# A change to a kernel

A Trainium2 kernel in raw Bass. Each change is traced through the code before it is run; then its result is given, and at the end why.

## The inputs

From the reference program:

~~~python
D_MODEL = 1024
BATCH = 1
SEQ = 256
DEPTH = 1
CHUNK = 64
EPS = 1e-6
D_CONV = D_MODEL
CONV_K = 31
SSM_EXPAND = 2
D_INNER = SSM_EXPAND * D_MODEL
SSM_HEADDIM = 64
SSM_HEADS = D_INNER // SSM_HEADDIM
SSM_GROUPS = 4
SSM_HPG = SSM_HEADS // SSM_GROUPS
SSM_STATE = 128
SSM_CONV_K = 4
N_BRANCHES = 2
IN_GLU = 2 * D_CONV
IN_Z = D_INNER
IN_XBC = D_INNER + 2 * SSM_GROUPS * SSM_STATE
IN_DT = SSM_HEADS
IN_GATE = N_BRANCHES * D_MODEL
D_IN_PROJ = IN_GLU + IN_Z + IN_XBC + IN_DT + IN_GATE
MOE_GROUPS = 8
MOE_EXPERTS_PER_GROUP = 8
N_EXPERTS = MOE_GROUPS * MOE_EXPERTS_PER_GROUP
MOE_TOP_K = 2
D_FF_EXPERT = D_MODEL // 2
MOE_BLOCK = 128
DEPTH_2 = 2
MLA_HEADS = 8
MLA_NOPE = 64
MLA_ROPE = 32
MLA_QK = MLA_NOPE + MLA_ROPE
MLA_V = 64
MLA_Q_RANK = 384
MLA_KV_RANK = 256
ROPE_BASE = 10000.0
Q_BLOCK = 128
GLA_HEADS = 4
GLA_DK = 64
GLA_DV = 128
GLA_GATE_RANK = 16
GLA_TAU = 16.0
GLA_CHUNK = 64
S5_CH = 512
S5_GROUP = 16
S5_GROUPS = S5_CH // S5_GROUP
S5_STATE = 64
def setup_inputs(seed=0):
    out = dict(first_inputs(seed))
    for name, value in second_inputs(seed + 1).items():
        if name != "x":
            out[name + "_2"] = value
    return out
def setup_inputs(seed=0):
    import zlib
    import numpy as np
    out = dict(_drawn_inputs(seed))
    spreads = {}
    factors = {'norm1_g': 7.474,
     'cv_dw_b': 8.0,
     'cv_ln_g': 8.0,
     'cv_ln_b': 8.0,
     'ssm_conv_b': 8.0,
     'd_skip': 99.575,
     'ssm_norm_g': 8.0,
     'b_grp': 8.0,
     'b_er': 7.026,
     'norm1_g_2': 2.864,
     'mla_q_norm_g_2': 8.0,
     'mla_kv_norm_g_2': 8.0,
     'mla_q_head_g_2': 8.0,
     'mla_k_head_g_2': 8.0,
     'gla_b_gate_2': 2.951,
     'gla_out_g_2': 5.898,
     's5_lam_re_2': 64.0,
     's5_lam_im_2': 16.573,
     's5_b_re_2': 31.744,
     's5_b_im_2': 31.768,
     's5_c_re_2': 32.36,
     's5_c_im_2': 32.544,
     's5_log_dt_2': 21.202,
     's5_b_glu_2': 58.622,
     'gate_b_2': 8.0,
     'norm2_g_2': 4.143}
    for name, (base, spread) in spreads.items():
        noise = np.random.default_rng([zlib.crc32(name.encode()), seed]).standard_normal(out[name].shape)
        drawn = base * np.exp(spread * noise) if base else spread * noise
        out[name] = jnp.asarray(drawn.astype(out[name].dtype))
    for name, factor in factors.items():
        out[name] = (out[name] * factor).astype(out[name].dtype)
    return out
~~~

## The kernel

This version passes the check below. Parts that the changes do not touch are left out, as marked.

~~~python
from contextlib import ExitStack
import numpy as np
import concourse.bass as bass
from concourse import mybir
F32 = mybir.dt.float32
I32 = mybir.dt.int32
U32 = mybir.dt.uint32
F32R = mybir.dt.float32r
ALU = mybir.AluOpType
ACT = mybir.ActivationFunctionType
AX = mybir.AxisListType
D = 1024
T = 256
# ... lines 14 to 20 left out
NEXP = 64
# ... lines 22 to 33 left out
CONST = [("ident", 128), ("ones", 128), ("amask", 128), ("lmask", 128), ("before", 128), ("iota", 256), ("upto", 64),
# ... lines 35 to 45 left out
    "mm_pt": ("mm_x", 24), "mm_q": ("x_turned", 8),
    "angle": ("ada_row", 12), "eb": ("exp", 32), "exped": ("ln1p", 1), "gate_ln": ("n1", 8), "gelu": ("silu_c", 1), "glu": ("sg", 8),
    "groot": ("uc_high", 8), "gsq": ("xa", 24), "head_root": ("xt", 24), "mg_high": ("yc_high", 8), "n_high": ("z_high", 8), "hid_high": ("zg", 32),
    "at": ("centred", 8), "bc": ("col", 1), "branch": ("conv", 24), "demodulated": ("decay", 32), "fraction": ("dt", 1), "gate_in": ("gt", 4),
    "gqk": ("mod", 12), "h_mid": ("mu", 1), "h_out": ("n1_scaled", 8), "head_sum": ("pads", 2), "hid_low": ("rest", 1), "hid_sq": ("taps", 8),
    "inner": ("ut", 8), "ket": ("uc_low", 8), "latent": ("uc_unit", 8), "mg": ("weighed", 32), "mg_low": ("xdt", 8), "n_low": ("y", 16),
    "n_mid": ("yc", 8), "neg_max": ("yc_low", 8), "oa": ("yz", 16), "ob": ("z_low", 8), "oc": ("zn", 16), "outer": ("eps", 2),
}
class Line:
    def __init__(self, e, sem):
        self.e, self.sem, self.count, self.last = e, sem, {}, None
    def after(self, *results):
        for r in results:
            self.e.wait_ge(*r)
        if not results and self.last is not None:
            self.e.wait_ge(*self.last)
            self.last = None
        return self.e
    def done(self, ins, sem=None):
        sem = self.sem if sem is None else sem
        n = self.count[sem.name] = self.count.get(sem.name, 0) + 1
        ins.then_inc(sem, 1)
        self.last = (sem, n)
        return self.last
class Ring:
    def __init__(self, e, banks, named, emptied):
        self.e, self.banks, self.open, self.named, self.emptied = e, list(banks), set(), named, emptied
    def take(self, name):
        b = next(b for b in self.banks if b not in self.open)
        self.banks.remove(b)
# ... lines 76 to 81 stand in the diff
    def until(self, b, sem, n):
        self.open.discard(b)
        self.emptied[b] = (sem, n)
class Kernel:
    def __init__(self, nc, ctx, a, out):
        self.nc, self.ctx, self.a, self.out = nc, ctx, a, out
        self.sems = {}
        self.pb = [ctx.enter_context(nc.psum_tensor(f"pb{i}", [128, 512], F32)) for i in range(8)]
        self.h = self.sb("h", [128, NK, T])
        po, pn = offsets(PAR)
        co, cn = offsets(CONST)
        ro, rn = offsets(ROWS)
        self.par_t, self.const_t, self.rows_t = self.sb("par", [128, pn]), self.sb("const", [128, cn]), self.sb("rows", [128, rn])
        self.par = lambda name: self.par_t[:, po[name][0]:po[name][0] + po[name][1]]
        self.con = lambda name: self.const_t[:, co[name][0]:co[name][0] + co[name][1]]
        self.row = lambda name: self.rows_t[:, ro[name][0]:ro[name][0] + ro[name][1]]
        self.mod = self.sb("mod", [128, 48])
        self.gain = self.sb("gain", [128, 16])
        self.misc = self.sb("misc", [128, 256])
        self.tab = self.sb("tab", [128, NMORE + 4], I32)
        with ExitStack() as first:
            self.ring = first.enter_context(nc.sbuf_tensor("ring", [128, NSLOT, 4096], F32))
            self.ar = first.enter_context(nc.sbuf_tensor("ar", [128, 93, 256], F32))
        self.sb("raw", [128, 2, 4096])
        self.parts = self.sb("parts", [128, 4, 4096], F32R)
        self.act = self.sb("act", [128, 80, 256], F32R)
        self.eps = self.misc[:, 0:1]
        self.quarter = self.misc[:, 2:3]
        self.sc = self.misc[:, 8:16]
        self.held, self.bank = {}, {}
# ... lines 112 to 130 left out
        dst = self.ring[0:shape[0], i, 0:n]
        return dst.rearrange("p (k n) -> p k n", k=shape[1]) if len(shape) == 3 else dst
    def turn(self, e, out, x, n=128):
        return e.transpose(out, x, self.con("ident")[0:n, 0:n])
    def group(self, e, out, pairs):
        for i, (l, r) in enumerate(pairs):
            ins = e.matmul(out, l, r, start=(i == 0), stop=(i == len(pairs) - 1))
        return ins
def w_tile(w, k0, k1, c0, c1):
    return w[128 * k0:128 * k1, c0:c1].rearrange("(k p) n -> p k n", p=128)
SQ = {"n1": 0, "y": 8, "ln": 24, "h": 32, "moe": 40, "in0": 48, "cq0": 56, "ckv0": 59, "mid0": 61, "in1": 69, "cq1": 77, "ckv1": 80,
      "mid1": 82}
ROOT = {"n1": 0, "y": 1, "ln": 5, "h": 6, "moe": 7, "in0": 8, "cq0": 9, "ckv0": 10, "mid0": 11, "in1": 12, "cq1": 13, "ckv1": 14, "mid1": 15}
SUMS = 7
def square(k, o, x, g):
    if g >= 2:
        o.e.wait_ge(*k.at("squared_sum", g - 1))
    o.done(o.after().activation(k.tiles(85 + g % 2, 1)[:, 0, :], x, ACT.Square), k.s("square"))
def square_sum(k, e, g, r, first, last):
    e.wait_ge(*k.at("square", g + 1))
    if first and r:
        e.wait_ge(*k.at("root", r))
    e.matmul(k.pb[SUMS][:, 0:T], k.con("ones"), k.tiles(85 + g % 2, 1)[:, 0, :], start=first, stop=last).then_inc(k.s("squared_sum"), 1)
def root(k, o, r, end, width):
    o.e.wait_ge(*k.at("squared_sum", end))
    if r:
        o.e.wait_ge(*k.at("inverse", r))
    o.done(o.after().activation(k.tiles(87, 1)[:, 0, :], k.pb[SUMS][:, 0:T], ACT.Sqrt, scale=1.0 / width, bias=k.eps), k.s("root"))
def inverse(k, o, r):
# ... lines 160 to 165 stand in the diff
    out = [("ada", blk) for blk in range(4)]
    for blk in range(2):
        out += [("b", blk), ("a", blk)]
    out += [("x", blk) for blk in range(6)] + [("dt", 0)]
    n = 0
    for h in range(34):
        if fills_at(h):
            if n % 4 == 0:
                out.append(("f", n // 4))
            n += 1
        if h % 4 == 0 and h < 32:
            out.append(("ada", 4 + h // 4))
    return out
LOADS = mixer_loads()
TAIL_LOADS = [("cv", 0), ("f", 7), ("cv", 1)] + [("ssm", i) for i in range(4)] + [("mix", i) for i in range(2)]
AFTER.update({f"layer_slot{i}": (f"slot{i}", 16 * len(LOADS[i::4])) for i in range(4)})
AFTER.update({f"ff_raw{i}": (f"raw{i}", 16 * len(TAIL_LOADS[i::2])) for i in range(2)})
TAIL_GROUPS = [4, 8, 10, 12, 14, 16, 20, 24]
def mixer_used(k, what, i):
    name, n = {"ada": ("ada_rows", i + 1), "b": ("mm_b", 4 * i + 4), "a": ("mm_a", 4 * i + 4), "x": ("mm_x", 4 * i + 4),
               "dt": ("mm_dt", 1), "f": ("mm_f", 4 * i + 4)}[what]
    return k.at(name, n)
def mixer_slot(k, e, what, i, shape):
    n = LOADS.index((what, i))
    e.wait_ge(*k.at(f"slot{n % 4}", 16 * (n // 4 + 1)))
    return k.slot(n % 4, shape)
def mixer_sp(k, e):
    a, w_in = k.a, k.a["w_in"]
    e.dma_start(k.par_t[:, :], a["par"]).then_inc(k.s("par"), 16)
    e.dma_start(k.h[:, :, :], a["xT"].rearrange("(k p) n -> p k n", p=128)).then_inc(k.s("x"), 16)
    e.dma_start(k.const_t[:, :], a["const"]).then_inc(k.s("const"), 16)
    for n, (what, i) in enumerate(LOADS):
# ... lines 198 to 200 left out
        wide = 32 if what == "dt" else 512
        w = a["w_ada"] if what == "ada" else w_in
        e.dma_start(k.slot(n % 4, [128, 8, wide]), w_tile(w, 0, 8, c0, c0 + wide)).then_inc(k.s(f"slot{n % 4}"), 16)
# ... lines 204 to 237 left out
        self.ucl, self.uch, self.zl, self.zh = k.act[:, 8:16, :], k.act[:, 72:80, :], k.act[:, 40:56, :], k.act[:, 24:40, :]
        self.yc, self.tmp = k.tiles(16, 8), k.tiles(82, 2)
        self.ycl, self.ych = k.act[:, 16:24, :], k.act[:, 0:8, :]
def halves(k, j, shape):
    n = shape[0] * shape[1]
    return [k.parts[:, 2 - 2 * (j % 2) + i, 0:n].rearrange("p (k n) -> p k n", k=shape[0]) for i in range(2)]
def ada_rows(k, e, ring, blk):
    w = mixer_slot(k, e, "ada", blk, [128, 8, 512])
    b = ring.take(("ada", blk))
    for i in range(2):
        for j in range(4):
            kt = 2 * j + i
            ins = e.matmul(k.pb[b][32 * j:32 * j + 32, :], k.sc[:, kt:kt + 1].to_broadcast([128, 32]), w[:, kt, :], start=(i == 0), stop=(i == 1))
    ins.then_inc(k.s("ada_rows"), 1)
    ring.until(b, *k.at("ada_row", blk + 1))
def ada_columns(k, e, ring, blk):
    b = ring.take(("mod", blk))
    e.wait_ge(*k.at("ada_row", blk + 1))
    for i in range(4):
        ins = e.matmul(k.pb[b][:, i:i + 1], k.scratch(17, 512)[:, 128 * i:128 * i + 128], k.con("first"), start=True, stop=True)
    ins.then_inc(k.s("ada_columns"), 1)
    ring.until(b, *k.at("mod", blk + 1))
def mixer_pe(k, e, emptied):
    m_ = Mix(k)
    n1, uc, xa, z = m_.n1, m_.uc, m_.xa, m_.z
    ring = Ring(e, [0, 1, 2, 3, 4, 5, 6], k.bank, emptied)
    e.wait_ge(*k.at("const", 16))
    for i in range(8):
        square_sum(k, e, i, 0, i == 0, i == 7)
    e.wait_ge(*k.at("silu_c", 1))
# ... lines 268 to 279 stand in the diff
        for i in range(4):
            b, ins = product(("b", 4 * blk + i), w, 128 * i)
            ins.then_inc(k.s("mm_b"), 1)
            ring.until(b, *k.at("sg", 4 * blk + i + 1))
        w = mixer_slot(k, e, "a", blk, [128, 8, 512])
        for i in range(4):
            b, ins = product(("a", 4 * blk + i), w, 128 * i)
            ins.then_inc(k.s("mm_a"), 1)
            ring.until(b, *k.at("ut", 4 * blk + i + 1))
    for blk in range(6):
        w = mixer_slot(k, e, "x", blk, [128, 8, 512])
        for i in range(4):
            b, ins = product(("x", 4 * blk + i), w, 128 * i)
            ins.then_inc(k.s("mm_x"), 1)
            ring.until(b, *k.at("xt", 4 * blk + i + 1))
    b, ins = product(("dt", 0), mixer_slot(k, e, "dt", 0, [128, 8, 32]), 0, 32)
# ... lines 296 to 301 stand in the diff
    ins.then_inc(k.s("dt_turned"), 1)
    ring.until(b, *k.at("col", 1))
    fills = [0]
    sums = []
    def filler():
        n = fills[0]
        if n == 32:
            return
        fills[0] += 1
        if n // 4 == 7:
            e.wait_ge(*k.at("raw1", 16))
            w = k.slot(1, [128, 8, 512])
        elif n % 4 == 0:
            w = mixer_slot(k, e, "f", n // 4, [128, 8, 512])
        else:
            w = k.slot(LOADS.index(("f", n // 4)) % 4, [128, 8, 512])
        b, ins = product(("f", n), w, 128 * (n % 4))
        ins.then_inc(k.s("mm_f"), 1)
        ring.until(b, *k.at("zg", n + 1))
    def prepare(grp):
        bm, cm = xa[:, 16 + grp, :], xa[:, 20 + grp, :]
        b = ring.take(("cb", grp))
        p = k.pb[b]
        e.wait_ge(*k.at("xa", 24))
        e.matmul(p[:, 0:256], bm[:, 0:128], cm, start=True, stop=True)
        e.matmul(p[:, 256:384], bm[:, 128:256], cm[:, 128:256], start=True, stop=True).then_inc(k.s("cb"), 1)
        ring.until(b, *k.at("gt", grp + 1))
        for tt in range(2):
            b = ring.take(("xdt", 2 * grp + tt))
            for m in range(4):
# ... lines 332 to 334 left out
    def decay(h):
# ... lines 336 to 338 left out
        e.matmul(k.pb[b][:, 0:T], k.con("ident")[0:32, h:h + 1].to_broadcast([32, 128]), m_.cs, start=True, stop=True).then_inc(k.s("cs_row"), 1)
# ... lines 340 to 380 left out
    k.group(e, k.pb[b][:, 0:T], [(k.con("ones"), uc[:, m, :]) for m in range(8)]).then_inc(k.s("mean_sum"), 1)
# ... lines 382 to 453 left out
    o.done(o.after().activation(m_.ex, m_.ex, ACT.Exp, scale=-1.0))
    o.done(o.after().activation(m_.ea, k.par("alog")[0:32, :], ACT.Exp))
    o.done(o.after().activation(m_.ex, m_.ex, ACT.Ln, bias=1.0), k.s("ln1p"))
# ... lines 457 to 543 left out
def mixer_ve(k, e, o):
# ... lines 545 to 566 left out
    def run_taps(n):
        for _ in range(min(n, ready[0] - taps[0])):
# ... lines 569 to 600 left out
    for i in range(2):
        s = slice(128 * i, 128 * i + 128)
        o.done(o.after().tensor_tensor_scan(cs[:, s], k.con("ones")[0:32, :], ex[:, s], 0.0, ALU.mult, ALU.add))
# ... lines 604 to 606 left out
    def prepare(grp):
# ... lines 608 to 610 left out
        o.done(e.tensor_tensor(gtb[:, 0:128], p[:, 0:128], k.con("lmask"), ALU.mult))
        o.done(e.tensor_copy(gtb[:, 128:256], p[:, 128:256]))
        o.done(e.tensor_tensor(gtb[:, 256:384], p[:, 256:384], k.con("lmask"), ALU.mult), k.s("gt"))
        for tt in range(2):
# ... lines 615 to 710 left out
class Moe:
    def __init__(self, k):
# ... lines 713 to 718 left out
        self.gm, self.em, self.em2, self.gi, self.ei, self.ei2, self.oh8, self.el, self.el2 = (pair(8) for _ in range(9))
        self.pr = pair(64)
        self.neg, self.ssum, self.gif, self.eif, self.eif2, self.dv, self.ex = (self.new(2) for _ in range(7))
        self.junk = pair(8)
        self.ef, self.wt, self.dst = (pair(2) for _ in range(3))
        self.oh, self.ppr = (self.new(256).rearrange("p (t j n) -> p t j n", t=2, j=2) for _ in range(2))
        self.asg = pair(64)
        self.cnt, self.nb, self.bend, self.bs = (self.new(1)[0:64, :] for _ in range(4))
        self.over, self.cmp, self.dg = self.new(8)[0:64, :], self.new(NMORE)[0:64, :], self.new(64)[0:64, :]
        self.pos, self.far, self.base, self.first = (pair(2) for _ in range(4))
# ... lines 729 to 739 left out
QUADS = NEXP // 4
# ... lines 741 to 746 left out
def in_pair(q):
    return q % 2 if q < QUADS else 0
def all_quads(k, e, quad):
    for q in range(QUADS):
        if q == QUADS - 1:
# ... lines 752 to 754 left out
    in_sections(k, e, quad, count, QUADS)
# ... lines 756 to 758 left out
        e.wait_ge(*k.at("combined", q))
        if q + 1 < NBLK // 4:
            in_sections(k, e, quad, count, q + 1)
def moe_sp(k, e):
    a = k.a
    def used(n):
        q, r, half = n // 24, n % 24 // 8, n % 8 // 4
        return k.at("mm_13", 4 * q + 2 * r + half + 1) if r < 2 else k.at("mm_2", 2 * q + half + 1)
    def quad(q):
        if q == NEAR // 4:
            e.wait_ge(*k.at("table", 2))
        if q >= NEAR // 4:
            xs = [e.value_load(k.tab[0:1, 4 * q - NEAR + j:4 * q - NEAR + j + 1], min_val=0, max_val=NEXP - 1) for j in range(4)]
        for r, name in enumerate(("w1", "w3", "w2")):
            kt = 4 if r < 2 else 2
            for half in range(2):
                for j in range(4):
                    n = 24 * q + 8 * r + 4 * half + j
                    if n >= HALVES:
                        e.wait_ge(*used(n - HALVES))
                    elif n >= 4 and n % 4 == 0:
                        e.wait_ge(*k.at("mm_tail", 20 if n == 4 else 24))
                    w = a[name][4 * q + j:4 * q + j + 1] if q < NEAR // 4 else a[name][bass.ds(xs[j], 1)]
                    src = w.rearrange("a (p k) n -> p (a k) n", p=128)[:, kt * half:kt * half + kt, :]
                    e.dma_start(half_slot(k, n, [128, kt, 2048 // kt]), src).then_inc(k.s(f"expert{n % HALVES}"), 16)
    all_quads(k, e, quad)
def moe_pe(k, e, emptied):
    v = Moe(k)
    emptied[SUMS] = k.at("root", ROOT["h"] + 1)
    ring = Ring(e, [0, 1, 2, SUMS], k.bank, emptied)
# ... lines 789 to 794 stand in the diff
            ins = e.matmul(k.pb[lg[tt]][:, 0:72], v.n2[:, i, 128 * tt:128 * tt + 128], v.wr[:, i, :], start=(i == 0), stop=(i == 7))
    ins.then_inc(k.s("mm_rt"), 1)
    for tt in range(2):
        ring.until(lg[tt], *k.at("lg", tt + 1))
    for tt in range(2):
        for half in range(2):
            b = ring.take(("nt", 2 * tt + half))
            for i in range(4):
                ins = k.turn(e, k.pb[b][:, 128 * i:128 * i + 128], v.n2[:, 4 * half + i, 128 * tt:128 * tt + 128])
            ins.then_inc(k.s("n2_turned"), 1)
# ... lines 805 to 810 stand in the diff
        ring.until(b, *k.at("pos", tt + 1))
    more = ring.take(("count", 0))
    k.group(e, k.pb[more][0:64, 0:1], [(v.asg[:, i, :], ones[:, 0:1]) for i in range(2)]).then_inc(k.s("counted"), 1)
    def count_more(step):
        p = k.pb[more]
        e.wait_ge(*k.at("blocks", step))
        if step == 1:
            k.group(e, p[0:64, 2:3], [(k.con("upto")[0:64, :], v.nb)]).then_inc(k.s("counted"), 1)
        else:
            e.matmul(p[0:1, 4:4 + NMORE], ones[0:64, 0:1], v.cmp, start=True, stop=True)
            e.matmul(p[0:1, 4 + NMORE:5 + NMORE], v.nb, ones[0:64, 0:1], start=True, stop=True)
            e.matmul(p[:, PLACES:PLACES + 64], ones[0:64, :], v.dg, start=True, stop=True).then_inc(k.s("counted"), 1)
            ring.until(more, *k.at("dst", 2))
    def slot(n, shape):
        e.wait_ge(*k.at(f"expert{n % HALVES}", 16 * (n // HALVES + 1)))
        return half_slot(k, n, shape)
    def combine(q):
        i = in_pair(q)
# ... lines 829 to 834 stand in the diff
        for m in range(8):
            ins = e.matmul(moe_sum(k, m), v.yb[i][:, 128 * m:128 * m + 128], v.swt[i], start=(q == 0 and m % 2 == 0), stop=(q == QUADS - 1 and m % 2 == 1))
        ins.then_inc(k.s("moe_summed" if q == QUADS - 1 else "combined"), 1)
# ... lines 838 to 843 stand in the diff
            b = ring.take(("xg", 2 * q + half))
            for m in range(4):
                kt = 4 * half + m
                ins = k.group(e, k.pb[b][:, 128 * m:128 * m + 128], [(v.nt[:, tt, kt:1024:8], v.sel[i][:, tt, :]) for tt in range(2)])
            ins.then_inc(k.s("mm_xg"), 1)
            ring.until(b, *k.at("xg", 2 * q + half + 1))
        if q == 0:
            count_more(1)
        elif q < QUADS:
            combine(q - 1)
        e.wait_ge(*k.at("xg", 2 * q + 2))
        for r in range(2):
            b = ring.take(("h", 2 * q + r))
            for half in range(2):
                w = [slot(24 * q + 8 * r + 4 * half + j, [128, 4, 512]) for j in range(4)]
                for m in range(4):
                    kt = 4 * half + m
                    for j in range(4):
                        ins = e.matmul(k.pb[b][32 * j:32 * j + 32, :], v.xg[i][:, kt, 32 * j:32 * j + 32], w[j][:, m, :], start=(kt == 0), stop=(kt == 7))
                ins.then_inc(k.s("mm_13"), 1)
            if q == 0 and r == 0:
                count_more(2)
            ring.until(b, *k.at("gated" if r else "silu_h", q + 1))
            if r == 0:
                b = ring.take(("swt", q))
                e.wait_ge(*k.at("sw", q + 1))
                for tt in range(2):
                    ins = k.turn(e, k.pb[b][:, 128 * tt:128 * tt + 128], v.sw[i][:, tt, :])
                ins.then_inc(k.s("sw_turned"), 1)
                ring.until(b, *k.at("swt", q + 1))
        b = ring.take(("ht", q))
        e.wait_ge(*k.at("gated", q + 1))
        for m in range(4):
            ins = k.turn(e, k.pb[b][:, 128 * m:128 * m + 128], v.hs[i][:, m:512:4])
        ins.then_inc(k.s("h_turned"), 1)
        ring.until(b, *k.at("ht", q + 1))
# ... lines 880 to 885 stand in the diff
                for c in range(2):
                    for j in range(4):
                        ins = e.matmul(k.pb[yb[c]][32 * j:32 * j + 32, :], v.ht[i][:, kt, 32 * j:32 * j + 32], w[j][:, m, 512 * c:512 * c + 512],
                                       start=(kt == 0), stop=(kt == 3))
            ins.then_inc(k.s("mm_2"), 1)
        ring.until(yb[0], *k.at("y_low", q + 1))
        ring.until(yb[1], *k.at("y_high", q + 1))
        if q >= QUADS:
# ... lines 894 to 901 stand in the diff
    e.wait_ge(*k.at("root", ROOT["moe"]))
    for m in range(8):
        e.wait_ge(*k.at("square", SQ["moe"] + 2 * m + 2))
        e.matmul(k.pb[SUMS][:, :], k.con("ones"), both_squares(k, m).rearrange("p t n -> p (t n)"), start=(m == 0), stop=(m == 7)).then_inc(k.s("squared_sum"), 2)
def moe_ac(k, e, o):
    v = Moe(k)
    root(k, o, ROOT["h"], SQ["moe"], D)
    for i in range(8):
        e.wait_ge(*k.at("n2_scaled", i + 1))
        o.done(o.after().activation(v.n2[:, i, :], v.n2[:, i, :], ACT.Identity, bias=k.mod[:, 24 + i:25 + i]), k.s("n2"))
    for n in range(4):
        e.wait_ge(*k.at("n2_turned", n + 1))
        o.done(o.after().activation(v.nt[:, n // 2, 512 * (n % 2):512 * (n % 2) + 512], k.pb[k.bank["nt", n]][:, :], ACT.Copy), k.s("nt"))
    for tt in range(2):
        e.wait_ge(*k.at("neg", tt + 1))
        o.done(o.after().activation(v.junk[:, tt, :], v.lg[:, tt, 0:8], ACT.Exp, bias=v.neg[:, tt:tt + 1], accum_out=v.ssum[:, tt:tt + 1]), k.s("group_sum"))
        e.wait_ge(*k.at("dv", tt + 1))
        o.done(o.after().activation(v.ex[:, tt:tt + 1], v.dv[:, tt:tt + 1], ACT.Exp), k.s("ex"))
    def quad(q):
        i = in_pair(q)
        e.wait_ge(*k.at("mm_13", 4 * q + 2))
        if q >= 2:
            e.wait_ge(*k.at("h_turned", q - 1))
        o.done(o.after().activation(v.hs[i], k.pb[k.bank["h", 2 * q]][:, :], ACT.Silu), k.s("silu_h"))
        e.wait_ge(*k.at("sw_turned", q + 1))
        if q >= 2:
            e.wait_ge(*k.at("combined", q - 1))
        o.done(o.after().activation(v.swt[i], k.pb[k.bank["swt", q]][:, 0:256], ACT.Copy), k.s("swt"))
        e.wait_ge(*k.at("mm_2", 2 * q + 2))
        o.done(o.after().activation(v.yb[i][:, 0:512], k.pb[k.bank["yb", 2 * q]][:, :], ACT.Copy), k.s("y_low"))
    all_quads(k, e, lambda q: (o.after() if q == QUADS else None, quad(q)))
# ... lines 933 to 945 left out
def moe_ve(k, e, o):
    v = Moe(k)
    iota, lg = k.con("iota"), v.lg
# ... lines 949 to 963 left out
    t = [o.done(o.after(t[tt]).tensor_scalar(v.oh8[:, tt, :], iota[:, 0:8], v.gif[:, one[tt]], None, ALU.is_equal)) for tt in both]
    t = [o.done(o.after(t[tt]).tensor_tensor(v.pr[:, tt, :].rearrange("p (g n) -> p g n", n=8), lg[:, tt, 8:72].rearrange("p (g n) -> p g n", n=8),
                                             v.oh8[:, tt, :].unsqueeze(2).to_broadcast([128, 8, 8]), ALU.mult)) for tt in both]
    for tt in both:
# ... lines 968 to 972 left out
    t = [o.done(o.after(t[tt]).tensor_scalar(v.el2[:, tt, :], iota[:, 0:8], v.eif[:, one[tt]], -3.0e38, ALU.is_equal, ALU.mult)) for tt in both]
    f = [o.done(e.scalar_tensor_tensor(v.ef[:, tt, 0:1], v.gif[:, one[tt]], 8.0, v.eif[:, one[tt]], ALU.mult, ALU.add)) for tt in both]
    t = [o.done(o.after(t[tt]).tensor_tensor(v.el2[:, tt, :], v.el2[:, tt, :], v.el[:, tt, :], ALU.add)) for tt in both]
    for tt in both:
        o.done(o.after(f[tt]).tensor_scalar(v.oh[:, tt, 0, :], iota[:, 0:64], v.ef[:, tt, 0:1], None, ALU.is_equal))
# ... lines 978 to 981 left out
    t = [o.done(o.after(t[tt]).tensor_scalar(v.oh[:, tt, 1, :], iota[:, 0:64], v.ef[:, tt, 1:2], None, ALU.is_equal)) for tt in both]
    for tt in both:
        o.done(o.after(t[tt]).tensor_tensor(v.asg[:, tt, :], v.oh[:, tt, 0, :], v.oh[:, tt, 1, :], ALU.add), k.s("asg"))
    for tt in both:
# ... lines 986 to 988 left out
    for tt in both:
# ... lines 990 to 995 left out
    for tt in both:
# ... lines 997 to 1002 left out
        for tt in both:
            o.done(o.after(t[tt]).tensor_tensor(v.wt[:, tt, 1:2], v.wt[:, tt, 0:1], v.ex[:, one[tt]], ALU.mult))
    def count_more(step):
        p = k.pb[k.bank["count", 0]]
        e.wait_ge(*k.at("counted", step + 1))
        if step == 0:
            o.done(o.after().tensor_copy(v.cnt, p[0:64, 0:1]))
            o.done(o.after().tensor_scalar(v.over, k.con("kthr")[0:64, :], v.cnt, None, ALU.is_lt))
            o.done(o.after().tensor_reduce(v.nb, v.over, AX.X, ALU.add), k.s("blocks"))
        elif step == 1:
            o.done(o.after().tensor_copy(v.bend, p[0:64, 2:3]))
            o.done(o.after().tensor_scalar(v.cmp, iota[0:64, 0:NMORE], v.bend, None, ALU.is_ge))
            o.done(o.after().tensor_scalar(v.bs, v.bend, v.nb, float(BLKROWS), ALU.subtract, ALU.mult))
            o.done(o.after().tensor_scalar(v.bs, v.bs, k.con("shift")[0:64, :], None, ALU.add))
            o.done(o.after().tensor_scalar(v.dg, k.con("ident")[0:64, 0:64], v.bs, None, ALU.mult), k.s("blocks"))
# ... lines 1018 to 1029 left out
    def quad(q):
# ... lines 1031 to 1035 left out
        t = [[o.done(e.tensor_scalar(v.eq[:, tt, j, :], iota[:, 0:128], 128.0 * q, place[:, tt, j:j + 1], ALU.add, ALU.is_equal)) for j in both] for tt in both]
        for tt in both:
# ... lines 1038 to 1054 left out
        for tt in both:
# ... lines 1056 to 1068 left out
    all_quads(k, e, lambda q: (o.after() if q == QUADS else None, quad(q)))
# ... lines 1070 to 1094 left out
def emptied(name, l):
# ... lines 1096 to 1099 left out
def after_unit(k, e, l, name):
    sem, n = emptied(name, l)
    e.wait_ge(*k.at(sem, n))
class Units:
    def __init__(self, parts):
        self.parts, self.n = parts, 0
    def more(self, count=1):
        for _ in range(count):
            if self.n < FRONT or self.late:
                self.n += next(self.parts, 0)
# ... lines 1110 to 1113 left out
def weave(units, mla, s5, decays, gla):
    tracks = [s5]
    def side(steps, tiles):
        for _ in range(steps):
            for track in tracks:
                next(track, None)
# ... lines 1120 to 1127 left out
    tracks.pop()
    for _ in decays:
# ... lines 1130 to 1133 left out
    for _ in s5:
# ... lines 1135 to 1191 left out
class Slots:
# ... lines 1193 to 1195 left out
    def load(self, e, name, shape, src):
        i = next(j % 4 for j in range(self.at, self.at + 4) if self.free[j % 4] != "held")
# ... lines 1198 to 1217 left out
def layer_sp(k, e, l, slots):
# ... lines 1219 to 1259 left out
    for br, (name, _) in enumerate(BRANCHES):
# ... lines 1261 to 1275 left out
    slots.give("raw", "ff_low", 2 * (NSPLIT * l + 1))
def mla_steps():
    for tt in range(2):
        yield 1, 1
        for i in range(2):
            yield 1, 1
            yield 1, 1
    yield "projected"
    yield "decays"
    for step in range(4):
        yield 2, 1
        yield 1, 1
def gla_steps():
    yield 2, 2
    yield 2, 1
    yield 2, 1
    yield 2, 1
    yield 2, 1
    yield 8, 4
def layer_pe(k, e, l, emptied_by):
    v = Layer(k, l)
    n = v.n
    ring, s5_ring, mla_ring = (Ring(e, banks, k.bank, emptied_by) for banks in ([0, 1], [2, 3], [5, 6, 7]))
    def landed(name, shape):
        i, count = k.held[l, name]
        e.wait_ge(*k.at(f"layer_slot{i}", count))
        return k.slot(i, shape)
    def unit_parts():
        for i, (name, cols, at, wide, on) in enumerate(UNITS):
            if cols:
# ... lines 1306 to 1311 stand in the diff
                ins = k.group(e, k.pb[b][:, 0:wide], [(n[:, j, ts], w[:, j, at:at + wide]) for j in range(8)])
            else:
                ins = k.group(e, k.pb[b][0:wide, 0:T], [(w[:, j, at:at + wide], n[:, j, :]) for j in range(8)])
            ins.then_inc(k.s("mm_unit"), 1)
            sem, count = emptied(name, l)
            ring.until(b, *k.at(sem, count))
            yield 1
    units = Units(unit_parts())
    def mla():
        for key, x in ((f"cq{l}", 3), (f"ckv{l}", 2)):
            for i in range(x):
                square_sum(k, e, SQ[key] + i, ROOT[key], i == 0, i == x - 1)
        emptied_by[SUMS] = k.at("root", ROOT[f"ckv{l}"] + 1)
        yield 1, 2
        wq, wk = landed("wq", [128, 3, 768]), landed("wk", [128, 2, 1024])
        e.wait_ge(*k.at("latent", 5 * l + 5))
        for tt in range(2):
            ts = slice(128 * tt, 128 * tt + 128)
            for hb in range(2):
                at = 4 * l + 2 * tt + hb
                b = mla_ring.take(("q", at))
                k.group(e, k.pb[b][:, 0:384], [(v.cq[:, j, ts], wq[:, j, 384 * hb:384 * hb + 384]) for j in range(3)]).then_inc(k.s("mm_q"), 1)
                mla_ring.until(b, *k.at("qm", at + 1))
                b = mla_ring.take(("kv", at))
                k.group(e, k.pb[b][:, :], [(v.ckv[:, j, ts], wk[:, j, 512 * hb:512 * hb + 512]) for j in range(2)]).then_inc(k.s("mm_kv"), 1)
                mla_ring.until(b, *k.at("v", at + 1))
# ... lines 1338 to 1343 stand in the diff
                    b = mla_ring.take(("qkt", at))
                    for j in range(4):
                        ins = k.turn(e, k.pb[b][0:96, 128 * j:128 * j + 128], x[:, 4 * hb + j, :])
                    ins.then_inc(k.s("mm_turn"), 1)
                    mla_ring.until(b, *k.at("qkt", at + 1))
                yield 1, 1
        yield "decays"
        e.wait_ge(*k.at("qkt", 8 * l + 8))
        for step in range(4):
            tt, hb = divmod(step, 2)
            nk, ts = 128 * (tt + 1), slice(128 * tt, 128 * tt + 128)
            for j2 in range(2):
                at = 8 * l + 2 * step + j2
                b = mla_ring.take(("score", at))
                for j in range(2):
                    h = 4 * hb + 2 * j2 + j
                    ins = e.matmul(k.pb[b][:, 256 * j:256 * j + nk], v.qt[0:96, h, ts], v.kt[0:96, h, 0:nk], start=True, stop=True)
                ins.then_inc(k.s("mm_s"), 1)
                mla_ring.until(b, *k.at("scored", at + 1))
            yield 2, 1
            ob = mla_ring.take(("o", 4 * l + step))
            e.wait_ge(*k.at("prob", 4 * l + step + 1))
            for kt in range(tt + 1):
                at = prob_turned(l, step, kt)
                b = mla_ring.take(("pt", at))
                for j in range(4):
                    ins = k.turn(e, k.pb[b][:, 128 * j:128 * j + 128], v.sc[step % 2][:, j, 128 * kt:128 * kt + 128])
                ins.then_inc(k.s("mm_pt"), 1)
                mla_ring.until(b, *k.at("pt", at + 1))
            yield 1, 1
# ... lines 1374 to 1390 left out
    def gla():
# ... lines 1392 to 1406 left out
        for tt in range(2):
# ... lines 1408 to 1423 left out
        for b in db:
            mla_ring.until(b, *k.at("st", l + 1))
        ib = [mla_ring.take(("ib", 2 * l + i)) for i in range(2)]
        e.wait_ge(*k.at("at", 2 * l + 2))
        for h in range(4):
            i = h // 2
            for c in range(4):
                sp, tt = 64 * (c % 2), c // 2
                ins = e.matmul(k.pb[ib[c % 2]][:, 64 * (2 * h + tt):64 * (2 * h + tt) + 64], v.gv[sp:sp + 64, tt, 128 * h:128 * h + 128],
                               v.at[sp:sp + 64, h % 2, 64 * (2 * i + tt):64 * (2 * i + tt) + 64], start=True, stop=True)
        ins.then_inc(k.s("mm_inner"), 1)
        for i in range(2):
            mla_ring.until(ib[i], *k.at("inner", 2 * l + i + 1))
        eb = [mla_ring.take(("eb", 2 * l + i)) for i in range(2)]
        e.wait_ge(*k.at("st", l + 1))
        for h in range(4):
            i, hp = h // 2, 64 * (h % 2)
            for c in range(1, 4):
                ins = e.matmul(k.pb[eb[h % 2]][:, 64 * (4 * i + c):64 * (4 * i + c) + 64], v.st[hp:hp + 64, i, c - 1, :],
                               v.gqt[hp:hp + 64, i, 64 * c:64 * c + 64], start=True, stop=True)
        ins.then_inc(k.s("mm_outer"), 1)
        for i in range(2):
            mla_ring.until(eb[i], *k.at("outer", 2 * l + i + 1))
        yield 2, 1
        for i in range(2):
            b = mla_ring.take(("gss", 2 * l + i))
            e.wait_ge(*k.at("gsq", 2 * l + i + 1))
            e.matmul(k.pb[b][:, :], k.con("ones"), v.gsq[:, 2 * i:2 * i + 2, :].rearrange("p h n -> p (h n)"), start=True, stop=True).then_inc(k.s("gss"), 1)
            mla_ring.until(b, *k.at("groot", 2 * l + i + 1))
# ... lines 1453 to 1458 stand in the diff
            for i in range(2):
                ins = e.matmul(k.pb[b][:, 256 * i:256 * i + 256], v.bt[i][r0:r0 + 32, c, :], v.su[r0:r0 + 32, c, :], start=True, stop=True)
            s5_ring.until(b, *k.at("demodulated", 16 * l + 2 * u + q + 1))
        ins.then_inc(k.s("mm_in"), 1)
    def s5():
        for _ in range(5):
            yield
        units.upto("su3")
        after_unit(k, e, l, "su3")
        e.wait_ge(*k.at("s5_bc", 320 * (l + 1)))
        inputs(0)
        for u in range(8):
            if u < 7:
                yield
                inputs(u + 1)
            yield
# ... lines 1475 to 1480 stand in the diff
                for j, (z, i) in enumerate(((v.pr, 0), (v.pi, 0), (v.sx, 1), (v.sy, 1))):
                    ins = e.matmul(k.pb[4][r0:r0 + 32, 0:T], v.ct[i][:, 2 * u + q, :], z[:, q, :], start=(j == 0), stop=(j == 3))
            ins.then_inc(k.s("mm_out"), 1)
        w = landed("glu", [128, 4, 512])
        e.wait_ge(*k.at("gelu", 4 * l + 4))
        for m in range(4):
            b = ring.take(("glu", 4 * l + m))
            k.group(e, k.pb[b][:, 0:T], [(w[:, i, 128 * m:128 * m + 128], v.oc[:, i, :]) for i in range(4)]).then_inc(k.s("mm_glu"), 1)
            ring.until(b, *k.at("glu", 4 * l + m + 1))
    weave(units, mla(), s5(), decays(), gla())
    units.late = True
    emptied_by[4] = k.at("s5_y", 4 * l + 4)
    wide = Ring(e, [0, 1, 2, 3, 4, 5, 6], k.bank, emptied_by)
    ring = wide
    for br, (name, x) in enumerate(zip([b[0] for b in BRANCHES], (v.oa, v.ob, v.oc))):
        w = landed(name, [128, 4, 1024])
        e.wait_ge(*k.at(("oa", "ob", "oc")[br], (4 * l + 4, 2 * l + 2, l + 1)[br]))
        for m in range(8):
            at = 24 * l + 8 * br + m
            b = wide.take(("branch", at))
            k.group(e, k.pb[b][:, 0:T], [(w[:, i, 128 * m:128 * m + 128], x[:, i, :]) for i in range(4)]).then_inc(k.s("mm_branch"), 1)
            wide.until(b, *k.at("branch", at + 1))
        if br == 1:
            units.more(8)
    def halved_product(b, j, i, x, first, last, late=None, late_from=0):
        wl, wh = halves(k, j, [8, 512])
        c0 = 128 * i
        for kt in range(8):
            xl, xh = x(kt)
            if late:
                e.wait_ge(*k.at(late, late_from + kt + 1))
            e.matmul(k.pb[b][:, 0:T], wh[:, kt, c0:c0 + 128], xh, start=(first and kt == 0), stop=False)
            e.matmul(k.pb[b][:, 0:T], wl[:, kt, c0:c0 + 128], xh, start=False, stop=False)
            ins = e.matmul(k.pb[b][:, 0:T], wh[:, kt, c0:c0 + 128], xl, start=False, stop=(last and kt == 7))
# ... lines 1515 to 1520 stand in the diff
            b = wide.take(("ff", 72 * l + m))
            if j < 2:
                halved_product(b, j, i, lambda kt: (v.mgl[:, kt, :], v.mgh[:, kt, :]), True, True, "mg_low", 8 * l)
                wide.until(b, *k.at("h_mid", 8 * l + m + 1))
                if m >= 2:
                    square_sum(k, e, mid + m - 2, ROOT[f"mid{l}"], m == 2, False)
                if m == 7:
                    square_sum(k, e, mid + 6, ROOT[f"mid{l}"], False, False)
                    square_sum(k, e, mid + 7, ROOT[f"mid{l}"], False, True)
            else:
                halved_product(b, j, i, lambda kt: (v.nl[:, kt, :], v.nh[:, kt, :]), True, True, "n_low", 8 * l)
                wide.until(b, *k.at("relu", 32 * l + m - 7))
    for half in range(2):
        bs = [wide.take(("ff2", 8 * l + 4 * half + i)) for i in range(4)]
        for kb in range(4):
            j = 10 + 4 * half + kb
            e.wait_ge(*k.at("ff_low", 2 * (NSPLIT * l + j + 1)))
            e.wait_ge(*k.at("hid_low", 32 * l + 8 * kb + 8))
            for i in range(4):
                halved_product(bs[i], j, i, lambda kt: (v.low[8 * kb + kt], v.high[8 * kb + kt]), kb == 0, kb == 3)
                if kb == 3:
                    m = 4 * half + i
                    wide.until(bs[i], *k.at("h_out", 8 * l + m + 1))
                    if l == 0 and m >= 2:
                        square_sum(k, e, SQ["in1"] + m - 2, ROOT["in1"], m == 2, False)
    if l == 0:
        for m in (6, 7):
            square_sum(k, e, SQ["in1"] + m, ROOT["in1"], False, m == 7)
    else:
        for n in range(4):
            b = wide.take(("out", n))
# ... lines 1552 to 1581 left out
def layer_ac(k, e, o, l):
# ... lines 1583 to 1586 left out
    def unit_parts():
        for i, (name, cols, at, wide, on) in enumerate(UNITS):
# ... lines 1589 to 1601 left out
    def mla():
        for x, wide, key, width in ((v.cq, 3, f"cq{l}", 384), (v.ckv, 2, f"ckv{l}", 256)):
            for i in range(wide):
                square(k, o, x[:, i, :], SQ[key] + i)
            root(k, o, ROOT[key], SQ[key] + wide, width)
        yield 1, 2
        for tt in range(2):
# ... lines 1609 to 1634 left out
        o.done(o.after().activation(v.x, v.x, ACT.Exp, scale=-1.0))
        o.done(o.after().activation(v.x, v.x, ACT.Ln, bias=1.0), k.s("gate_ln"))
# ... lines 1637 to 1662 left out
    def table(u):
# ... lines 1664 to 1667 left out
        for q in range(2):
            o.done(e.activation(s[:, q, :], k.con("iota"), ACT.Identity, scale=v.p["ph"][:, 2 * u + q:2 * u + q + 1]), k.s("angle"))
        e.wait_ge(*k.at("fraction", 8 * l + u + 1))
        t = o.done(e.activation(c, s, ACT.Abs))
        o.done(o.after(t).activation(s, s, ACT.Sin, scale=6.283185))
# ... lines 1673 to 1742 left out
def layer_ve(k, e, o, l):
# ... lines 1744 to 1749 left out
    def unit_parts():
        for i, (name, cols, at, wide, on) in enumerate(UNITS):
            if on == "ve":
                e.wait_ge(*k.at("mm_unit", NUNIT * l + i + 1))
                to, _ = unit_place(v, name)
                acc = k.pb[k.bank["unit", l, i]]
                o.done(e.tensor_copy(to, acc[0:16, 0:T] if name == "lr" else acc[:, 0:wide]), k.s("unit_ve"))
            yield 1
    units = Units(unit_parts())
    def mla():
        for x, wide, key, g, last in ((v.cq, 3, f"cq{l}", f"qng{l}", "cq2"), (v.ckv, 2, f"ckv{l}", f"kvg{l}", "ckv1")):
# ... lines 1761 to 1763 left out
            for i in range(wide):
                o.done(e.scalar_tensor_tensor(x[:, i, :], x[:, i, :], k.par(g)[:, i:i + 1], inv, ALU.mult, ALU.mult), k.s("latent"))
        yield 1, 2
        for tt in range(2):
# ... lines 1768 to 1779 left out
            for i, (x, g) in enumerate(((v.qm, f"qhg{l}"), (v.km, f"khg{l}"))):
# ... lines 1781 to 1789 left out
                cos, sin = (k.con(c)[:, 16 * tt:16 * tt + 16].unsqueeze(1).to_broadcast([128, 8, 16]) for c in ("cos", "sin"))
# ... lines 1791 to 1801 left out
        am = k.con("amask").unsqueeze(1).to_broadcast([128, 2, 128])
# ... lines 1803 to 1833 left out
    def decays():
# ... lines 1835 to 1844 left out
        for i in range(2):
            for c in range(4):
# ... lines 1847 to 1849 left out
                o.done(e.tensor_tensor_scan(v.bc[:, i, s], k.con("ones")[:, 0:64], v.x[:, i, s], 0.0, ALU.mult, ALU.add),
                       k.s("bc") if (i, c) == (1, 3) else None)
    def gla():
# ... lines 1853 to 1865 left out
        for b in range(2):
            o.done(o.after().tensor_tensor(v.at[:, b, :].rearrange("p (s n) -> p s n", s=4), k.pb[k.bank["ga", 2 * l + b]][:, 0:256].rearrange("p (s n) -> p s n", s=4),
                                           k.con("m64").unsqueeze(1).to_broadcast([128, 4, 64]), ALU.mult), k.s("at"))
# ... lines 1869 to 1911 left out
    def s5():
# ... lines 1913 to 1951 left out
        wide = [b.rearrange("p q n -> p (q n)").rearrange("p (s n) -> p s n", s=16) for b in (pr, pi, x)]
        tt_(wide[0], ct[1], cib, ALU.mult)
        tt_(wide[1], ct[0], cib, ALU.mult)
        tt_(wide[2], ct[1], crb, ALU.mult)
        tt_(ct[0], ct[0], crb, ALU.mult)
        tt_(ct[0], ct[0], wide[0], ALU.subtract)
        stt_(ct[1], wide[1], -1.0, wide[2], ALU.mult, ALU.subtract, k.s("s5_c"))
# ... lines 1959 to 2085 left out
def build(nc, a, out):
    with ExitStack() as ctx:
        k = Kernel(nc, ctx, a, out)
        with nc.Block() as block:
            @block.sync
            def _(e):
# ... lines 2092 to 2094 left out
                e.wait_ge(*k.at("mm_2", 2 * QUADS))
# ... lines 2096 to 2099 left out
            def _(e):
# ... lines 2101 to 2106 left out
            def _(e):
# ... lines 2108 to 2113 left out
            def _(e):
# ... lines 2115 to 2120 left out
            def _(e):
# ... lines 2122 to 2126 left out
def lay_out(i):
# ... lines 2128 to 2146 left out
    table = np.zeros((128, sum(w for _, w in PAR)), np.float32)
    for name, (at, width) in offsets(PAR)[0].items():
        table[:cols[name].shape[0], at:at + width] = cols[name]
    line = np.zeros((1, sum(w for _, w in ROWS)), np.float32)
# ... lines 2151 to 2160 left out
def constants():
# ... lines 2162 to 2167 left out
    made = {"ident": p == q, "ones": np.ones((128, 128)), "amask": np.where(q <= p, 0.0, -3.0e38), "lmask": q >= p,
            "before": p < q, "iota": np.broadcast_to(np.arange(256), (128, 256)), "upto": (p <= q)[:, 0:64],
            "first": p % 32 == 0, "m64": q[:, 0:64] >= p % 64,
            "kthr": np.arange(8) * BLKROWS + 65536.0 * ((p < NEAR) & (q[:, 0:8] == 0)), "shift": BLKROWS * (NEAR - (p < NEAR)), "cos": np.cos(ang), "sin": np.sin(ang)}
    return np.ascontiguousarray(np.concatenate([made[n] for n, _ in CONST], axis=1).astype(np.float32))
# ... lines 2173 to 2187 left out
~~~

## The check

Each version is built for the chip and then run in the instruction-level simulator with its race detector on. The run must end, and the outputs must be finite and agree with the reference within bounds. A version can fail by a data race, a semaphore race, a deadlock, NaN or inf, wrong values, a read of memory that it has not written, or a refusal by the build. The simulator fills memory that was never written with NaN and refuses most reads of bytes that still belong to an earlier tile.

## Change 1, to the kernel above

~~~diff
--- before.py
+++ after.py
@@ -76,6 +76,11 @@
         self.banks.append(b)
         self.open.add(b)
         self.named[name] = b
+        if b in self.emptied:
+            self.e.wait_ge(*self.emptied.pop(b))
+        return b
+    def spare(self):
+        b = next(b for b in self.banks if b not in self.open)
         if b in self.emptied:
             self.e.wait_ge(*self.emptied.pop(b))
         return b
@@ -160,6 +165,9 @@
     o.e.wait_ge(*k.at("root", r + 1))
     o.done(o.after().reciprocal(k.tiles(88, 1)[:, 0, :], k.tiles(87, 1)[:, 0, :]), k.s("inverse"))
     return k.tiles(88, 1)[:, 0, :]
+def idle(k, e, n, b):
+    for _ in range(n):
+        e.matmul(k.pb[b][:, 0:T], k.con("ones"), k.con("iota"), start=True, stop=True)
 def fills_at(h):
     return h % 4 != 3
 def mixer_loads():
@@ -268,12 +276,14 @@
     ada_rows(k, e, ring, 0)
     for blk in range(4):
         if blk < 3:
+            idle(k, e, 8, ring.spare())
             ada_rows(k, e, ring, blk + 1)
         ada_columns(k, e, ring, blk)
     rhs = [n1[:, i, :] for i in range(8)]
     def product(name, w, c0, cols=128):
         b = ring.take(name)
         return b, k.group(e, k.pb[b][0:cols, 0:T], [(w[:, i, c0:c0 + cols], rhs[i]) for i in range(8)])
+    idle(k, e, 14, ring.spare())
     e.wait_ge(*k.at("n1", 8))
     for blk in range(2):
         w = mixer_slot(k, e, "b", blk, [128, 8, 512])
@@ -296,6 +306,7 @@
     ins.then_inc(k.s("mm_dt"), 1)
     ring.until(b, *k.at("dt", 1))
     b = ring.take(("col", 0))
+    idle(k, e, 24, ring.spare())
     e.wait_ge(*k.at("rest", 1))
     for i, x in enumerate((m_.dt[:, 0:128], m_.dt[:, 128:256], m_.cs[:, 0:128], m_.cs[:, 128:256], m_.rest)):
         ins = k.turn(e, k.pb[b][:, 32 * i:32 * i + 32], x, 32)
@@ -789,6 +800,8 @@
     ones = k.con("ones")
     e.wait_ge(*k.at("w_rt", 16))
     lg = [ring.take(("lg", tt)) for tt in range(2)]
+    e.wait_ge(*emptied[3])
+    idle(k, e, 16, 3)
     for i in range(8):
         e.wait_ge(*k.at("n2", i + 1))
         for tt in range(2):
@@ -805,6 +818,8 @@
             ring.until(b, *k.at("nt", 2 * tt + half + 1))
     for tt in range(2):
         b = ring.take(("place", tt))
+        if tt == 0:
+            idle(k, e, 10, 3)
         e.wait_ge(*k.at("asg", tt + 1))
         pairs = [(k.con("before"), v.asg[:, tt, :])] + [(ones, v.asg[:, 0, :])] * tt
         k.group(e, k.pb[b][:, 0:64], pairs).then_inc(k.s("place"), 1)
@@ -829,6 +844,8 @@
         if q == 0:
             for b in range(3, 7):
                 e.wait_ge(*emptied.pop(b))
+        if q == QUADS - 1:
+            idle(k, e, 14, ring.spare())
         e.wait_ge(*k.at("swt", q + 1))
         e.wait_ge(*k.at("y_low", q + 1))
         e.wait_ge(*k.at("y_high", q + 1))
@@ -838,6 +855,7 @@
     def quad(q):
         i = in_pair(q)
         if q == 0:
+            idle(k, e, 8, 3)
             e.wait_ge(*k.at("nt", 4))
         e.wait_ge(*k.at("sel", q + 1))
         for half in range(2):
@@ -880,6 +898,8 @@
         e.wait_ge(*k.at("ht", q + 1))
         yb = [ring.take(("yb", 2 * q + c)) for c in range(2)]
         for half in range(2):
+            if q == QUADS - 1:
+                idle(k, e, 16, ring.spare())
             w = [slot(24 * q + 16 + 4 * half + j, [128, 2, 1024]) for j in range(4)]
             for m in range(2):
                 kt = 2 * half + m
@@ -894,8 +914,8 @@
             combine(q)
     kept = {}
     all_quads(k, e, lambda q: (kept.update(emptied) if q == QUADS else None, quad(q)))
+    emptied.update(kept)
     combine(QUADS - 1)
-    emptied.update(kept)
     e.wait_ge(*emptied.pop(SUMS))
     for m in range(8):
         emptied[3 + m // 2] = k.at("h_moe", m + 1)
@@ -1306,6 +1326,7 @@
                 w = landed(name, [128, 8, cols[1] - cols[0]])
             b = ring.take(("unit", l, i))
             if i == 0:
+                idle(k, e, 36, ring.spare())
                 e.wait_ge(*k.at("n_in", 8 * l + 8))
             if name[:-1] in ("kpe", "gv"):
                 ts = slice(128 * int(name[-1]), 128 * int(name[-1]) + 128)
@@ -1338,6 +1359,7 @@
             yield 1, 1
             for i, x in enumerate((v.qm, v.km)):
                 yield 1, 1
+                idle(k, e, (24, 8, 16, 26)[2 * tt + i], ring.spare())
                 e.wait_ge(*k.at("roped", 4 * l + 2 * tt + i + 1))
                 for hb in range(2):
                     at = 8 * l + 4 * tt + 2 * i + hb
@@ -1453,6 +1475,8 @@
         yield 8, 4
     def inputs(u):
         c = u // 2
+        if u >= 3:
+            idle(k, e, 9, ring.spare())
         for q in range(2):
             b = s5_ring.take(("s5_in", 16 * l + 2 * u + q))
             r0 = 32 * (2 * (u % 2) + q)
@@ -1475,6 +1499,8 @@
             yield
             if u % 2 == 0 and (u or l):
                 e.wait_ge(*k.at("s5_y", 4 * l + u // 2))
+            if u == 7:
+                idle(k, e, 26, ring.spare())
             e.wait_ge(*k.at("scanned", 8 * l + u + 1))
             for q in range(2):
                 r0 = 32 * (2 * (u % 2) + q)
@@ -1515,6 +1541,8 @@
         ins.then_inc(k.s("mm_ff"), 1)
     mid = SQ[f"mid{l}"]
     for j in range(10):
+        if j == 2:
+            idle(k, e, 26, wide.spare())
         e.wait_ge(*k.at("ff_low", 2 * (NSPLIT * l + j + 1)))
         for i in range(4):
             m = 4 * j + i
~~~

### Trace

1. The hunks in order.
- `Ring.spare` returns the first bank not in `open`, waits on `emptied.pop(b)` if there is an entry, and neither rotates nor opens.
- `idle` issues n matmuls of `ones` by `iota` into `k.pb[b][:, 0:T]`, with no semaphore.
- Mixer: idles before `ada_rows`, before `n1`, and after `take(("col", 0))`.
- MoE start: `wait_ge(*emptied[3])`, then 16 idles in bank 3; later 10 (place) and 8 (quad 0) in bank 3.
- `combine(QUADS-1)`: 14 idles on a spare bank. Quad 15's second product: 16 idles per half on a spare bank.
- `emptied.update(kept)` moves ahead of `combine(QUADS - 1)`.
- Layer: idles in units, MLA, `inputs`, `s5` and before FF `j == 2`.

2. `idle` operands. `con("ones")` is 128 by 128 and `con("iota")` is 128 by 256, both F32 in SBUF. The output is 256 fp32, 1 KiB of a 2 KiB bank. `mixer_pe` waits `const` 16 before any idle, so the bytes are written. The operands are legal.

3. Can `start=True` in `idle` damage a live accumulation? The Trainium skill's PSUM page says the flag clears the bits of the whole bank over the written quadrants. `spare` skips open banks, and a closed bank has issued its last matmul and either has an `emptied` wait or had that wait consumed. A later group in the bank begins with `start=True`. The PSUM page also has matmuls complete in program order, so an idle, which takes all 128 rows, needs no wait against other PE matmuls. This closes for the data.

4. Mixer. `ada_rows(0)` takes bank 0. At blk 0 `spare` gives bank 1, with no entry, and `take` then gives 1. At the dt site `col` is open and `spare` skips it; the popped entry has already been waited on by the same queue. Bank 7, used for sums, is not in this ring. Closed.

5. Bank 3 in the MoE. `emptied[3]` is read without a pop, and `combine(0)` still pops 3 to 6, as before. Both later bank 3 idles precede `combine(0)`: quad 0 starts with one, and `combine(q - 1)` first runs in quad 1. The sum there starts at `q == 0 and m % 2 == 0`, which clears the bits the idles set, so no idle product stays in the sums. Closed.

6. Rotation of `Ring(e, [0, 1, 2, SUMS])` by hand, SUMS = 7.
- `lg`: 0, 1, leaving [2,7,0,1]. `nt`: 2, 7, 0, 1. `place`: 2, 7. `count`: 0, leaving [1,2,7,0] with 0 open.
- Quad 0: xg 1, 2; h (r=0) 7; `count_more(2)` closes 0 and 7 is closed; swt 0; h (r=1) 1; ht 2; yb 7, 0. The list is [1,2,7,0].
- Quad 1 repeats this: eight takes over four banks. Quad 15 ends the same way.

7. Quad 15, the new idle after the `yb` takes. Open is {7, 0} and the list is [1,2,7,0], so `spare` returns bank 1. Its entry is `gated` 16, set by `ring.until(b, *k.at("gated" if r else "silu_h", q + 1))`. `spare` waits on it and pops it. PE has already waited `gated` 16 before the `ht` turns, so the wait costs nothing. On half 1 bank 1 has no entry. After quad 15 `emptied` holds 0 (`y_low` or `y_high` 16), 7 (the other) and 2 (`ht` 16), with no entry for 1.

8. Does that missing entry matter? The lambda runs `kept.update(emptied) if q == QUADS`, so `kept` gets banks 0, 2 and 7 and not 1. Quads 16 and up are then emitted by `in_sections(k, e, quad, count, QUADS)`, which takes a runtime `count`. While they are emitted, Python still calls `take` and `until`: quad 16 takes bank 1 for xg with no wait and sets it to `xg` 33, then h (r=1) sets bank 1 to `gated` 17. The last emitted quad, NBLK // 4 - 1, leaves `emptied[1]` at `gated` NBLK // 4.

9. `emptied.update(kept)` now runs. Keys 0, 2 and 7 return to the counts of quad 15. Key 1 is not in `kept`, and `dict.update` removes nothing, so `emptied[1]` stays at `gated` NBLK // 4, a count reached only if every conditional quad ran. Before the change bank 1 was in `kept` with `gated` 16, and the restore covered it.

10. Who waits on it? `combine(QUADS - 1)` calls `ring.spare()`: nothing is open, the list is [1,2,7,0] after any whole number of quads, and so b = 1. PE waits `gated` >= NBLK // 4 unconditionally. The only increments shown are one per quad, after which PE waits `gated` q + 1. Could a skipped section still raise the count? The section bodies in lines 752 to 758 are left out. The printed code points the other way: `kept` itself restores the pre-section counts, and the sync queue waits `mm_2` at `2 * QUADS`.

11. Could every section run? `cnt` sums to 512 assignments and near blocks cover each expert's first block for experts below `NEAR`. `count` depends on routing, and reaching the last quad needs the extra blocks to come close to their maximum. On ordinary routing the last sections are skipped, `gated` stays short, and PE stops before `moe_summed`, leaving every consumer of the sums waiting.

12. `emptied.pop(SUMS)` after the combine: `spare` never picks 7 at these sites, so the key remains. No KeyError arises.

13. Layer sites. `unit_parts` takes one of [0, 1] and `spare` gives the other; each earlier unit was closed before its `yield`, so `next` finds a bank. `wide.spare()` at `j == 2` has seven banks, none open. `ring` in the closures is still [0, 1] during `weave`. Most of these add waits on earlier unit readers; the woven order on other engines is partly left out, so nothing more is claimed.

14. Forecast. Data overlap closes everywhere traced. The deciding fault is bank 1's entry, popped by quad 15's spare, absent from `kept`, refilled by conditional quads and awaited unconditionally in `combine(QUADS - 1)`. The likely result is a hang of PE; the remaining doubt is the unprinted section code and the runtime `count`.

Verdict before the run: it deadlocks (chance of passing: 13 in 100).

### Result

The version deadlocked.

~~~text
DeadlockException: Deadlock detected!
simulate(): machine quiescent with 53 timeline(s) still parked — deadlock:
  core 0 I-17207: parked on SemWait { wait: SyncWait { sync_type: semaphore, id: 196, ant_name: Some("s_moe_summed"), wait_mode: sem_ge_imm, wait_value: Some(1), wait_reg: None }, receive_overhead_ns: 7 }
  core 0 I-20325: parked on SemWait { wait: SyncWait { sync_type: semaphore, id: 197, ant_name: Some("s_h_moe"), wait_mode: sem_ge_imm, wait_value: Some(1), wait_reg: None }, receive_overhead_ns: 8 }
[cut]
~~~

## Trying a fix

Step 10 found it: PE likely waits for `gated` NBLK // 4 before `combine(QUADS - 1)` increments `moe_summed`, leaving I-17207 parked at 1. I-20325, at `s_h_moe` 1, likely follows. The message is cut. `spare` must keep its entry, so `kept` restores bank 1's `gated` 16.

~~~diff
--- before.py
+++ after.py
@@ -83,5 +83,5 @@
         b = next(b for b in self.banks if b not in self.open)
         if b in self.emptied:
-            self.e.wait_ge(*self.emptied.pop(b))
+            self.e.wait_ge(*self.emptied[b])
         return b
     def until(self, b, sem, n):
~~~

Bank 1's `gated` 16 now survives quad 15's two calls of `spare`, enters `kept`, and replaces the conditional count before `combine(QUADS - 1)`. A later `take` may repeat a satisfied wait, which is harmless because the counts only rise. The remaining risk is in the layer: most of its idles wait on unit readers whose woven order is partly left out, and the first deadlock could hide another there. A pass is still the likelier outcome. Chance of passing: 82 in 100.

The patched version passed the check.

The run confirms that keeping bank 1's entry clears the deadlock and that the layer idles bring no second fault in this check; the only wait that the patch lowers in the printed code is PE's in `combine(QUADS - 1)`, though PE's own line of the message is cut and the body of `in_sections` is left out. The patched version was not run on a chip. The patch cures the fault, giving up no idle and adding only repeated, already met waits. "`spare` must keep its entry" is too strong: dropping keys absent from `kept` before `emptied.update(kept)` would also do.

## Why change 1 failed

The rule comes from the code: a wait outside a runtime section may not need a count reached only inside it. `kept` upholds it only for keys present when it is copied, because `dict.update` deletes nothing. Before the change no `spare` popped bank 1's entry in quad 15, and `combine` took no ring bank. A chip would hang too; the Trainium skill's debugging page lists unsatisfiable semaphore waits as a cause of hangs.

The trace in hindsight. Steps 7 to 10 decided it; recounted, the rotation [1,2,7,0], `xg` 33 and `gated` 16, 17 and NBLK // 4 all hold.

Step 10 is false in "The only increments shown are one per quad": no printed line increments `gated`; one per quad is inferred from `k.at("gated", q + 1)`, and many `moe_ve` lines are left out.

Step 11 rested on a guess about routing, and "near blocks cover each expert's first block" needs `NEAR`, whose value is not printed. The deadlock, and the pass of the patched version, make it likely that the last quads were skipped. No second fault was named, and none showed.

To carry over. When a helper pops bookkeeping entries just before a snapshot taken around runtime-conditional code, check that no entry made inside that code outlives the restore, either because the snapshot holds its key or because the restore deletes it, since `dict.update` leaves other keys as waits that skipped sections cannot meet.
